# Hybrid adaLN block step: retention, spatial gating and feed-forward, prompt and samples

A Trainium2 kernel in Tile, and a series of changes to it. Each change is traced through the code, then its result is given.

The kernel keeps activations transposed, as 16 feature blocks of [128, 320] that hold 256 prompt columns and 64 sample columns, in one pool of `NSLOT` slots. The `w_in` projection runs over five chunks of k and adds 40 tiles into `z`; during the last chunk `after_tile` starts the spatial gate and the retention of each head pair, and the eight tiles of `G_ORDER` follow. Each product with `w_in`, `w_o`, `w_ff1` and `w_ff2` is three PE products of high and low F32R parts into PSUM, while the vector, scalar and GpSimd engines do elementwise work and the adaLN weights stream through `wp`. `w_o`, a residual with normalisation, and a feed-forward in four column groups finish `y`. Dependencies on tiles and slots, tracked from the order of the code, set waits between engines.

## The inputs

The reference program's inputs, by name, type and shape:

~~~text
x_prompt: float32 [1, 256, 2048]
x_sample: float32 [8, 8, 2048]
state_ret: float32 [1, 8, 8, 128, 128]
c_prompt: float32 [1, 2048]
c_sample: float32 [8, 2048]
w_ada: float32 [1, 2048, 12288]
b_ada: float32 [1, 12288]
g_pre_mix: float32 [1, 2048]
g_post_mix: float32 [1, 2048]
g_pre_ffn: float32 [1, 2048]
g_post_ffn: float32 [1, 2048]
w_in: float32 [1, 2048, 6144]
w_s: float32 [1, 8, 128, 128]
b_s: float32 [1, 8, 128]
ln_g: float32 [1, 1024]
ln_b: float32 [1, 1024]
w_o: float32 [1, 2048, 2048]
w_ff1: float32 [1, 2048, 8192]
w_ff2: float32 [1, 8192, 2048]
~~~

## The kernel

This version passes the check below.

~~~python
from contextlib import ExitStack
import numpy as np
import concourse.bass as bass
from concourse import mybir
from concourse._compat import with_exitstack
F32 = mybir.dt.float32
F32R = mybir.dt.float32r
AF = mybir.ActivationFunctionType
ALU = mybir.AluOpType
P = 128
D = 2048
KB = D // P
TP = 256
NB = 8
NS = 8
TS = NB * NS
T = TP + TS
H = 8
DK = 128
PAST = 2048
FF = 4 * D
NC_FF = 4
EPS = 1e-6
NSLOT = 104
NRAW = 4
NHALF = 3
EXTRA_LAST = 16
EXTRA_G = 1
EXTRA_O = 1
GATE_AT = 17
WL_POOL = 3
NPOOL = 4
NY_G = 4
CHUNKS = [1, 1, 2, 4, 8]
N_ORDER = [40 + i for i in range(8)]
for _h in range(8):
    N_ORDER += [_h, 8 + _h, 16 + _h]
U_ORDER = [32 + i for i in range(8)]
U_EARLY = True
if U_EARLY:
    N_ORDER += U_ORDER
    G_ORDER = [24 + i for i in range(8)]
else:
    G_ORDER = U_ORDER + [24 + i for i in range(8)]
ZT = len(N_ORDER)
def _per_piece(ci):
    return 8 if ci == 0 else 16 // CHUNKS[ci]
def _w_in_pieces():
    out, k0 = [], 0
    for ci, kc in enumerate(CHUNKS):
        nt = _per_piece(ci)
        for q in range(0, ZT, nt):
            out.append((list(range(k0, k0 + kc)), N_ORDER[q : q + nt]))
        k0 += kc
    return out + [(list(range(KB)), [t]) for t in G_ORDER]
def _ada_groups():
    pre, k0 = [], 0
    for kc in CHUNKS:
        if kc == 1:
            pre.append([KB + k0, k0])
        else:
            pre += [[KB + k, KB + k + 1, k, k + 1] for k in range(k0, k0 + kc, 2)]
        k0 += kc
    gt1 = [[2 * KB + 4 * q + j for j in range(4)] for q in range(4)]
    ffn = [[4 * KB + k, 4 * KB + k + 1, 3 * KB + k, 3 * KB + k + 1] for k in range(0, KB, 2)]
    gt2 = [[5 * KB + 4 * q + j for j in range(4)] for q in range(4)]
    return pre, gt1, ffn, gt2
@with_exitstack
def hybrid_step(ctx: ExitStack, tc, A, O):
    nc = tc.nc
    slots = ctx.enter_context(tc.tile_pool(name="slots", bufs=NSLOT))
    wp = ctx.enter_context(tc.tile_pool(name="wp", bufs=2))
    cp = ctx.enter_context(tc.tile_pool(name="cp", bufs=1))
    tp = ctx.enter_context(tc.tile_pool(name="tp", bufs=4))
    ps_acc = ctx.enter_context(tc.tile_pool(name="ps_acc", bufs=4, space=bass.MemoryType.PSUM))
    ps_ada = ctx.enter_context(tc.tile_pool(name="ps_ada", bufs=1, space=bass.MemoryType.PSUM))
    ps_sm = ctx.enter_context(tc.tile_pool(name="ps_sm", bufs=3, space=bass.MemoryType.PSUM))
    uid = [0]
    def nm(s):
        uid[0] += 1
        return f"{s}_{uid[0]}"
    def slot(s="z", dt=F32, shape=(P, T)):
        return slots.tile(list(shape), dt, tag="slot", name=nm(s))
    def small(s="sm"):
        return ps_sm.tile([P, 512], F32, tag="sm", name=nm(s))
    V, S, G, PE = nc.vector, nc.scalar, nc.gpsimd, nc.tensor
    def tt(out, a, b, op, eng=None):
        (eng or V).tensor_tensor(out=out, in0=a, in1=b, op=op)
    def sam(t):
        return t[:, TP:T].rearrange("p (b s) -> p b s", b=NB)
    def smod(m, f):
        return m[:, f, 1:9].unsqueeze(2).broadcast_to([P, NB, NS])
    eps = cp.tile([P, 1], F32, name="eps")
    V.memset(eps, EPS)
    cT = cp.tile([P, KB, 9], F32, name="cT")
    S.dma_start(cT, A["c"])
    csil = cp.tile([P, KB, 32], F32, name="csil")
    V.memset(csil, 0.0)
    S.activation(csil[:, :, 0:9], cT, AF.Silu)
    warm = cp.tile([P, 1], F32, name="warm")
    S.activation(warm, csil[:, 0, 0:1], AF.Abs_reciprocal_sqrt, bias=eps)
    vec = cp.tile([P, 160], F32, name="vec")
    S.dma_start(vec, A["vec"])
    cst = cp.tile([P, A["cst"].shape[1]], F32, name="cst")
    S.dma_start(cst, A["cst"])
    ident = cst[:, 0:128]
    ones = cst[:, 128:256]
    sel = cst[:, 384:416]
    sdec = cst[:, 272:288]
    crs = cst[:, 288:352].rearrange("p (h s) -> p h s", h=H)
    bm = cst[:, 352:384].rearrange("p (q b) -> p q b", q=4)
    bada = vec[:, 0:96]
    gvec = [vec[:, 96 + 16 * i : 112 + 16 * i] for i in range(4)]
    b1 = cp.tile([P, 96], F32, name="b1")
    V.tensor_scalar_add(b1, bada, 1.0)
    A1, SH1, G1, A2, SH2, G2 = [
        cp.tile([P, KB, 9], F32, name=n) for n in ("A1", "SH1", "G1", "A2", "SH2", "G2")
    ]
    mods = [SH1, A1, G1, SH2, A2, G2]
    def rsqrt_(out, var, n):
        y, a = [slot("rq") if n == T else tp.tile([P, n], F32, tag=f"rq{n}", name=nm("rq")) for _ in range(2)]
        S.activation(y, var, AF.Abs_reciprocal_sqrt, bias=eps)
        V.scalar_tensor_tensor(out=a, in0=y, scalar=-0.5, in1=y, op0=ALU.mult, op1=ALU.mult)
        V.scalar_tensor_tensor(out=a, in0=var, scalar=EPS, in1=a, op0=ALU.add, op1=ALU.mult)
        V.scalar_tensor_tensor(out=out, in0=a, scalar=1.5, in1=y, op0=ALU.add, op1=ALU.mult)
    def mean_part(pm, q, first, last):
        PE.matmul(pm[:, :T], ones, q, start=first, stop=last)
    def mean_rsqrt(parts, pm=None):
        if pm is None:
            pm = small("pm")
            for i, q in enumerate(parts):
                mean_part(pm, q, i == 0, i == len(parts) - 1)
        r = slot("r")
        rsqrt_(r, pm[:, :T], T)
        return r
    ada_piece = [0]
    def ada_group(feats):
        ncol = P * len(feats)
        nk = 2048 // ncol
        acc = None
        for pc in range(KB // nk):
            w = wp.tile([P, 2048], F32, tag="raw", bufs=NRAW, name=nm("adaw"))
            nc.sync.dma_start(w, A["w_ada"][ada_piece[0]])
            ada_piece[0] += 1
            if acc is None:
                acc = ps_ada.tile([P, 512], F32, tag="ada", name=nm("ada"))
            for k in range(nk):
                kb = pc * nk + k
                j = kb % 4
                PE.matmul(
                    acc[32 * j : 32 * j + 32, :ncol],
                    csil[:, kb, :],
                    w[:, k * ncol : (k + 1) * ncol],
                    start=kb < 4,
                    stop=kb >= KB - 4,
                    tile_position=(0, 32 * j),
                )
            if pc == KB // nk - 1:
                nf = len(feats)
                part = wp.tile([P, 512], F32, tag="part", name=nm("part"))
                V.transpose(part[:, :ncol], acc[:, :ncol])
                pv = part[:, :ncol].rearrange("p (i q r) -> p i q r", i=nf, q=4)
                pt = small("adaT")
                for q in range(4):
                    PE.matmul(pt[32 * q : 32 * q + 32, : 9 * nf], sel, pv[:, :, q, 0:9], start=True, stop=True, tile_position=(0, 32 * q))
                for i, f in enumerate(feats):
                    six, kb = f // KB, f % KB
                    src = pt[:, 9 * i : 9 * i + 9]
                    dst = mods[six][:, kb, :]
                    if six in (0, 3):
                        V.tensor_scalar(dst, src, bada[:, f : f + 1], None, op0=ALU.add)
                    else:
                        sc = (b1 if six in (1, 4) else bada)[:, f : f + 1]
                        gi = {1: 0, 2: 1, 4: 2, 5: 3}[six]
                        V.tensor_scalar(dst, src, sc, gvec[gi][:, kb : kb + 1], op0=ALU.add, op1=ALU.mult)
            yield
    def ada_seq(groups):
        for g in groups:
            yield from ada_group(g)
    def steps(it, n):
        for _ in range(n):
            next(it, None)
    def load_w(src, ncol=KB, eng=None):
        w = wp.tile([P, 2048], F32, tag="raw", bufs=NRAW, name=nm("raw"))
        nc.sync.dma_start(w[:, : P * ncol], src)
        blocks = []
        for c0 in range(0, ncol, 8):
            n = P * min(8, ncol - c0)
            wh = wp.tile([P, 1024], F32R, tag="wh", bufs=NHALF, name=nm("wh"))
            wl = wp.tile([P, 1024], F32R, tag="wl", bufs=NHALF, name=nm("wl"))
            r = w[:, P * c0 : P * c0 + n]
            S.copy(wh[:, :n], r)
            tt(wl[:, :n], r, wh[:, :n].bitcast(F32), ALU.subtract, eng)
            for i in range(0, n, P):
                blocks.append((wh[:, i : i + P], wl[:, i : i + P]))
        return blocks
    def mm3(acc, w, a, start, stop):
        wh, wl = w
        ah, al = a
        PE.matmul(acc[:, :T], wh, ah, start=start, stop=False)
        PE.matmul(acc[:, :T], wh, al, start=False, stop=False)
        PE.matmul(acc[:, :T], wl, ah, start=False, stop=stop)
    def new_acc():
        return ps_acc.tile([P, 512], F32, tag="acc", name=nm("acc"))
    def split(src, eng=None):
        hi, lo = slot("hi", F32R), slot("lo", F32R)
        S.copy(hi, src)
        tt(lo, src, hi.bitcast(F32), ALU.subtract, eng)
        return hi, lo
    def modulate(xt, r, Am, Sm, f, eng=None):
        t = slot("mt")
        V.scalar_tensor_tensor(out=t[:, :TP], in0=xt[:, :TP], scalar=Am[:, f, 0:1], in1=r[:, :TP], op0=ALU.mult, op1=ALU.mult)
        eng = eng or G
        tt(t[:, TP:], xt[:, TP:], r[:, TP:], ALU.mult, eng)
        tt(sam(t), sam(t), smod(Am, f), ALU.mult, eng)
        tt(sam(t), sam(t), smod(Sm, f), ALU.add, eng)
        hi, lo = slot("hi", F32R), slot("lo", F32R)
        S.activation(hi[:, :TP], t[:, :TP], AF.Identity, bias=Sm[:, f, 0:1])
        S.copy(hi[:, TP:], t[:, TP:])
        hb = hi.bitcast(F32)
        V.scalar_tensor_tensor(out=lo[:, :TP], in0=t[:, :TP], scalar=Sm[:, f, 0:1], in1=hb[:, :TP], op0=ALU.add, op1=ALU.subtract)
        tt(lo[:, TP:], t[:, TP:], hb[:, TP:], ALU.subtract)
        return hi, lo
    k0s = [sum(CHUNKS[:i]) for i in range(len(CHUNKS))]
    g_pre, g_gt1, g_ffn, g_gt2 = _ada_groups()
    ada_a, ada_b = ada_seq(g_pre), ada_seq(g_gt1 + g_ffn)
    ada_c = ada_seq(g_gt2)
    x = [slot("x") for _ in range(KB)]
    for i in range(KB):
        (G if i % 3 == 2 else nc.sync).dma_start(x[i], A["x"][i])
    sqx = []
    for i in range(KB):
        sq = slot("sq")
        if i % 2 == 0:
            S.activation(sq, x[i], AF.Square)
            sqx.append(sq)
        else:
            tt(sq, x[i], x[i], ALU.mult)
            tt(sqx[-1], sqx[-1], sq, ALU.add)
            if i % 4 == 3:
                tt(sqx[-2], sqx[-2], sqx[-1], ALU.add)
                sqx.pop()
    r1 = mean_rsqrt(sqx)
    steps(ada_a, 2 * CHUNKS[0])
    gateT = [None] * 8
    rope = {}
    sg = {}
    def sgu_loads():
        def ld(n, cols, src, rows=P):
            t = slot(n)
            nc.sync.dma_start(t[:rows, :cols], src)
            return t
        sg["lng"] = [ld("lng", 256, A["ln_g"][j].partition_broadcast(P)) for j in range(4)]
        sg["lnb"] = [ld("lnb", 256, A["ln_b"][j].partition_broadcast(P)) for j in range(4)]
        sg["tri"] = ld("tri", 192, A["tri"])
        sg["ws"] = [ld("ws", 256, A["w_s"][j]) for j in range(4)]
        sg["wss"] = [ld("wss", 256, A["w_ss"][j], TS) for j in range(2)]
        sg["bs"] = [ld("bs", 256, A["b_s"][j].partition_broadcast(P)) for j in range(4)]
        for n in ("cos", "sin"):
            rope[n] = ld(n, T, A[n])
    def sgu(vs):
        lng, lnb, tri = sg["lng"], sg["lnb"], sg["tri"]
        for j in range(4):
            w = sg["ws"][j][:, :256].rearrange("p (g t) -> p g t", g=2)
            tt(w, w, tri[:, :P].unsqueeze(1).broadcast_to([P, 2, P]), ALU.mult, G)
        for j in range(2):
            w = sg["wss"][j][:TS, :256].rearrange("p (g t) -> p g t", g=4)
            tt(w, w, tri[:TS, P : P + TS].unsqueeze(1).broadcast_to([TS, 4, TS]), ALU.mult, G)
        for j in range(8):
            S.activation(vs[j], vs[j], AF.Gelu_apprx_tanh)
        rows = [P, P, TS]
        gv = [[slot("gv") for _ in range(4)] for _ in range(3)]
        st = [tp.tile([P, 4, 6], F32, tag="st", name=nm("st")) for _ in range(3)]
        mv = cp.tile([P, 3, 2], F32, name="sgu_mv")
        V.memset(mv, 1.0)
        rs = cp.tile([P, 3], F32, name="sgu_rs")
        for t in range(3):
            n = rows[t]
            for j in range(4):
                pt = small("gvT")
                for e in range(2):
                    PE.transpose(pt[:n, P * e : P * (e + 1)], vs[2 * j + e][:, P * t : P * t + n], ident)
                S.copy(gv[t][j][:n, :256], pt[:n, :256])
                V.bn_stats(st[t][:n, j, :], gv[t][j][:n, :256])
            V.bn_aggr(mv[:n, t, :], st[t][:n])
        rsqrt_(rs, mv[:, :, 1], 3)
        for t in (2, 0, 1):
            n = rows[t]
            for j in range(4):
                g = gv[t][j][:n, :256]
                V.tensor_scalar(g, g, mv[:n, t, 0:1], rs[:n, t : t + 1], op0=ALU.subtract, op1=ALU.mult)
                tt(g, g, lng[j][:n, :256], ALU.mult, G)
                tt(g, g, lnb[j][:n, :256], ALU.add, G)
                if t == 2:
                    nc.sync.dma_start(O["v"][j], g)
        sg["gv"] = gv
    def sgu_gate():
        gv = sg.pop("gv")
        for j in range(4):
            ws, wss, bs = sg["ws"][j], sg["wss"][j // 2], sg["bs"][j]
            for e in range(2):
                pg = small("gate")
                cs = slice(P * e, P * (e + 1))
                for t in range(2):
                    PE.matmul(pg[:, P * t : P * (t + 1)], gv[t][j][:, cs], ws[:, cs], start=True, stop=True)
                PE.matmul(pg[:, TP:T], gv[2][j][:TS, cs], wss[:TS, TS * (2 * (j % 2) + e) : TS * (2 * (j % 2) + e + 1)], start=True, stop=True)
                gt = slot("gate")
                tt(gt[:, :TP].rearrange("p (c t) -> p c t", c=2), pg[:, :TP].rearrange("p (c t) -> p c t", c=2),
                   bs[:, cs].unsqueeze(1).broadcast_to([P, 2, P]), ALU.add)
                tt(sam(gt), pg[:, TP:T].rearrange("p (b s) -> p b s", b=NB),
                   bs[:, P * e : P * e + NS].unsqueeze(1).broadcast_to([P, NB, NS]), ALU.add)
                gateT[2 * j + e] = gt
    def rot(q):
        sw = slot("sw")
        S.copy(sw[0:64, :], q[64:128, :])
        S.copy(sw[64:128, :], q[0:64, :])
        tt(q, q, rope["cos"], ALU.mult)
        tt(sw, sw, rope["sin"], ALU.mult)
        tt(q, q, sw, ALU.add)
    oT = [None] * 8
    q_pad = [cp.tile([P, 272], F32, name=f"q_pad{i}") for i in range(2)]
    s_pad = [cp.tile([P, P], F32, name=f"s_pad{i}") for i in range(2)]
    for t in q_pad + s_pad:
        G.memset(t, 0.0)
    def ijs(a):
        return a.rearrange("p (i j s) -> p i j s", i=2, j=4)
    def rows_ijs(a):
        return a.rearrange("p (j c) -> p j c", j=4)[:, :, 0:16].rearrange("p j (i s) -> p i j s", i=2)
    def ret_pair(qkv, pr, o, mv):
        kts, vts = slot("kts"), slot("vts")
        os_ = slot("os")
        s0s, qs = [], []
        for e in range(2):
            h = 2 * pr + e
            q, k, v = qkv[e]
            rot(q)
            rot(k)
            s0 = [slot("s0") for _ in range(4)]
            for i in range(4):
                nc.sync.dma_start(s0[i][:, :256], A["s0"][h, i])
            dm = slot("dm")
            nc.sync.dma_start(dm, A["dmask"][h])
            rw = slice(64 * e, 64 * e + 64)
            c0 = TP if e == 0 else TP - 64
            nr = 64 if e == 0 else 128
            pv = small("pv")
            for t in range(2):
                PE.transpose(pv[:, P * t : P * (t + 1)], v[:, P * t : P * (t + 1)], ident)
            PE.transpose(pv[:nr, 256:384], v[:, c0:T], ident)
            vt = slot("vt")
            V.tensor_copy(vt[:, :256], pv[:, :256])
            V.tensor_copy(vts[rw, :128], pv[rw, 256:384])
            pk = small("pk")
            for t in range(2):
                PE.transpose(pk[:, P * t : P * (t + 1)], k[:, P * t : P * (t + 1)], ident)
            PE.transpose(pk[:nr, 256:384], k[:, c0:T], ident)
            kt = slot("kt")
            for t in range(2):
                S.activation(kt[:, P * t : P * (t + 1)], pk[:, P * t : P * (t + 1)], AF.Copy, scale=sdec[:, 2 * h + t : 2 * h + t + 1])
            S.copy(kts[rw, :128], pk[rw, 256:384])
            sc = small("sc")
            PE.matmul(sc[:, 0:256], k[:, 0:128], q[:, 0:256], start=True, stop=True)
            PE.matmul(sc[:, 256:384], k[:, 128:256], q[:, 128:256], start=True, stop=True)
            PE.matmul(sc[:nr, 384:448], k[:, c0:T], q[:, TP:T], start=True, stop=True)
            sT, sT1, sp = slot("sT"), slot("sT1"), s_pad[pr % 2]
            tt(sT[:, :256], sc[:, :256], dm[:, :256], ALU.mult)
            tt(sT1[:, :128], sc[:, 256:384], dm[:, :128], ALU.mult)
            tt(rows_ijs(sp[rw, :]), ijs(sc[rw, 384:448]), ijs(dm[rw, TP:T]), ALU.mult)
            qp = q_pad[e]
            tt(qp[:].rearrange("p (i r) -> p i r", i=2)[:, :, 0:128].rearrange("p i (j c) -> p i j c", j=4)[:, :, :, 0:8],
               ijs(q[:, TP:T]), crs[:, h, :].unsqueeze(1).unsqueeze(1).broadcast_to([P, 2, 4, NS]), ALU.mult)
            po = small("po")
            PE.matmul(po[:, 0:128], sT[:, 0:128], vt[:, 0:128], start=True, stop=True)
            PE.matmul(po[:, 128:256], sT[:, 128:256], vt[:, 0:128], start=True, stop=False)
            PE.matmul(po[:, 128:256], sT1[:, 0:128], vt[:, 128:256], start=False, stop=True)
            PE.matmul(po[:, 256:384], sp[rw, :], vts[rw, :128], start=True, stop=False)
            for i in range(2):
                for j in range(4):
                    b = 4 * i + j
                    PE.matmul(po[32 * j : 32 * j + 32, 256:384], qp[:, 128 * i + 32 * j : 128 * i + 32 * j + 32],
                              s0[b // 2][:, P * (b % 2) : P * (b % 2) + P], start=False, stop=i == 1, tile_position=(0, 32 * j))
            later.append((h, kt, vt))
            o[h] = slot("o")
            S.copy(o[h][:, :256], po[:, :256])
            S.copy(os_[:, P * e : P * (e + 1)], po[:, 256:384])
            s6 = tp.tile([P, 3, 6], F32, tag="st6", name=nm("st6"))
            m_ = mv[:, h % 4]
            for t in range(2):
                V.bn_stats(s6[:, t, :], o[h][:, P * t : P * (t + 1)])
                V.bn_aggr(m_[:, t, :], s6[:, t, :])
            V.bn_stats(s6[:, 2, :], os_[:, P * e : P * (e + 1)])
            V.bn_aggr(m_[:, 2, :], s6[:, 2, :])
            s0s.append(s0)
        for i in range(4):
            ve = slot("ve")
            tt(ve[:, :256].rearrange("p (b e) -> p b e", b=2), vts[:, :128].unsqueeze(1).broadcast_to([P, 2, P]),
               bm[:, pr, 2 * i : 2 * i + 2].unsqueeze(2).broadcast_to([P, 2, P]), ALU.mult, G)
            pns = [small("pn") for _ in range(2)]
            for e in range(2):
                rw = slice(64 * e, 64 * e + 64)
                PE.matmul(pns[e][:, :256], kts[rw, :128], ve[rw, :256], start=True, stop=True)
            for e in range(2):
                h = 2 * pr + e
                g8 = float((1.0 - 2.0 ** (-5.0 - h)) ** NS)
                sb = s0s[e][i][:, :256]
                V.scalar_tensor_tensor(out=sb, in0=sb, scalar=g8, in1=pns[e][:, :256], op0=ALU.mult, op1=ALU.add)
                nc.sync.dma_start(O["ss"][h, i], sb)
        return os_
    later = []
    def prompt_state():
        h, kt, vt = later.pop(0)
        pp = small("pp")
        for t in range(2):
            PE.matmul(pp[:, :P], kt[:, P * t : P * (t + 1)], vt[:, P * t : P * (t + 1)], start=t == 0, stop=t == 1)
        st = slot("stp")
        S.copy(st[:, :P], pp[:, :P])
        nc.sync.dma_start(O["sp"][h], st[:, :P])
    def ret_norm(hs, o, oss, mv):
        rs = tp.tile([P, 12], F32, tag="rs12", name=nm("rs12"))
        rsqrt_(rs, mv[:].rearrange("p h t c -> p (h t) c")[:, :, 1], 12)
        for h in hs:
            os_ = oss[(h % 4) // 2]
            pt = small("oT")
            for t in range(3):
                src = o[h][:, P * t : P * (t + 1)] if t < 2 else os_[:, P * (h % 2) : P * (h % 2) + P]
                i = 3 * (h % 4) + t
                V.tensor_scalar(src, src, mv[:, h % 4, t, 0:1], rs[:, i : i + 1], op0=ALU.subtract, op1=ALU.mult)
                PE.transpose(pt[:, P * t : P * (t + 1)], src, ident)
            ot = slot("oT")
            S.copy(ot[:, :TP], pt[:, :TP])
            V.tensor_copy(ijs(ot[:, TP:]), rows_ijs(pt[:, 256:384]))
            oT[h] = ot
    z = {}
    hx = []
    pend = {"o": {}, "oss": [], "mv": None}
    mix = [None] * KB
    def mix_u(j, src):
        a = slot("act")
        S.activation(a, src, AF.Gelu_apprx_tanh)
        tt(a, a, gateT[j], ALU.mult)
        mix[8 + j] = split(a)
    def mix_g(j, src):
        a = slot("act")
        S.activation(a, src, AF.Silu)
        tt(a, a, oT[j], ALU.mult)
        mix[j] = split(a)
    def after_tile(ti):
        if ti == 7:
            sgu([z.pop(t) for t in N_ORDER[:8]])
        elif ti == GATE_AT:
            sgu_gate()
        elif ti >= 32:
            mix_u(ti - 32, z.pop(N_ORDER[ti]))
        elif ti > 7 and (ti - 8) % 6 == 5:
            pr = (ti - 8) // 6
            qkv = [[z.pop(c * 8 + 2 * pr + e) for c in range(3)] for e in range(2)]
            if pr % 2 == 0:
                pend["o"], pend["oss"] = {}, []
                pend["mv"] = tp.tile([P, 4, 3, 2], F32, tag="mv", bufs=2, name=nm("mv"))
            pend["oss"].append(ret_pair(qkv, pr, pend["o"], pend["mv"]))
            if pr % 2 == 1:
                ret_norm([2 * pr - 2, 2 * pr - 1, 2 * pr, 2 * pr + 1], pend["o"], pend["oss"], pend["mv"])
    pieces = _w_in_pieces()
    offs = [0]
    for ks, ts_ in pieces:
        offs.append(offs[-1] + P * P * len(ks) * len(ts_))
    def w_in_piece(i):
        ks, ts_ = pieces[i]
        n = len(ks) * len(ts_)
        return load_w(A["w_in"][offs[i] : offs[i + 1]].rearrange("(p c) -> p c", p=P), n, G if i < WL_POOL else V)
    piece = 0
    for ci, kc in enumerate(CHUNKS):
        k0 = k0s[ci]
        last = ci == len(CHUNKS) - 1
        for k in range(k0, k0 + kc):
            hx.append(modulate(x[k], r1, A1, SH1, k, V if ci == 0 else G))
        if last:
            sgu_loads()
        nt = _per_piece(ci)
        npc = -(-ZT // nt)
        extra = 2 * CHUNKS[ci + 1] if not last else EXTRA_LAST
        done = 0
        for g in range(npc):
            w = w_in_piece(piece)
            piece += 1
            want = extra * (g + 1) // npc
            steps(ada_b if last else ada_a, want - done)
            done = want
            for t in range(min(nt, ZT - g * nt)):
                ti = g * nt + t
                f = N_ORDER[ti]
                acc = new_acc()
                for k in range(kc):
                    mm3(acc, w[t * kc + k], hx[k0 + k], k == 0, k == kc - 1)
                if ci == 0:
                    z[f] = slot("z")
                    if ti % 3 == 2:
                        V.tensor_copy(z[f], acc[:, :T])
                    else:
                        S.copy(z[f], acc[:, :T])
                elif kc == 1 and ti % 2 == 0:
                    tmp = slot("zt")
                    S.copy(tmp, acc[:, :T])
                    tt(z[f], z[f], tmp, ALU.add, G)
                else:
                    tt(z[f], z[f], acc[:, :T], ALU.add)
                if last:
                    after_tile(ti)
    for gi, f in enumerate(G_ORDER):
        w = w_in_piece(piece)
        piece += 1
        steps(ada_b, EXTRA_G)
        acc = new_acc()
        for k in range(KB):
            mm3(acc, w[k], hx[k], k == 0, k == KB - 1)
        (mix_u if f >= 32 else mix_g)(f % 8, acc[:, :T])
    def project(name, base, n, act, order, first4, extra, done, w0=None):
        m = 0
        while m < n:
            if m == 0 and first4:
                accs = [new_acc() for _ in range(4)]
                for pc in range(4):
                    w = w0 if w0 and pc == 0 else load_w(A[name][base + pc])
                    extra()
                    for kk in range(4):
                        k = order[4 * pc + kk]
                        for i in range(4):
                            mm3(accs[i], w[4 * kk + i], act[k], pc == 0 and kk == 0, pc == 3 and kk == 3)
                for i in range(4):
                    done(i, accs[i])
                m = 4
                continue
            w = load_w(A[name][base + m])
            extra()
            acc = new_acc()
            for i in range(KB):
                k = order[i]
                mm3(acc, w[k], act[k], i == 0, i == KB - 1)
            done(m, acc)
            m += 1
    xs = [None] * KB
    gm = [None] * KB
    sums = {}
    def add_sq(key, src, final):
        sq = slot("sq")
        S.activation(sq, src, AF.Square)
        if key not in sums:
            sums[key] = [sq]
        elif final:
            sums[key].append(sq)
        else:
            tt(sums[key][0], sums[key][0], sq, ALU.add, G)
    def scale_by(src, Gm, f):
        t = slot("gm")
        V.tensor_scalar(t[:, :TP], src[:, :TP], Gm[:, f, 0:1], None, op0=ALU.mult)
        tt(sam(t), src[:, TP:T].rearrange("p (b s) -> p b s", b=NB), smod(Gm, f), ALU.mult)
        return t
    def done_o(m, acc):
        add_sq("m", acc[:, :T], m == KB - 1)
        gm[m] = scale_by(acc, G1, m)
        xs[m] = slot("x")
        nc.sync.dma_start(xs[m], A["x"][m])
    ks_o = list(range(8, 16)) + list(range(8))
    nat = list(range(KB))
    project("w_o", 0, KB, mix, ks_o, True, lambda: steps(ada_b, EXTRA_O), done_o)
    w0 = load_w(A["w_ff1"][0])
    rm = mean_rsqrt(sums["m"])
    x1 = xs
    pm1 = small("pm")
    for f in list(range(KB - NPOOL, KB)) + list(range(KB - NPOOL)):
        e = V if f < KB - NPOOL else G
        tt(gm[f], gm[f], rm, ALU.mult, e)
        tt(xs[f], xs[f], gm[f], ALU.add, e)
        if e is G:
            tt(gm[f], x1[f], x1[f], ALU.mult, G)
        else:
            S.activation(gm[f], x1[f], AF.Square)
            if f % 4 == 3:
                steps(ada_b, 1)
            if f % 3 == 2:
                for _ in range(2):
                    prompt_state()
    while later:
        prompt_state()
    for f in range(KB):
        mean_part(pm1, gm[f], f == 0, f == KB - 1)
    r2 = mean_rsqrt(None, pm1)
    steps(ada_b, 100)
    h2 = [modulate(x1[f], r2, A2, SH2, f) for f in range(KB)]
    facc = [None] * KB
    for c in range(NC_FF):
        act = [None] * KB
        def done_1(m, acc):
            rl, a = slot("rl"), slot("a")
            S.activation(rl, acc[:, :T], AF.Relu)
            tt(a, rl, rl, ALU.mult, G)
            act[m] = split(a)
        project("w_ff1", 16 * c, KB, h2, nat, c == 0, lambda: steps(ada_c, 1) if c < 2 else None, done_1, w0 if c == 0 else None)
        def done_2(m, acc):
            if c == 0:
                facc[m] = slot("f")
                S.copy(facc[m], acc[:, :T])
                return
            tt(facc[m], facc[m], acc[:, :T], ALU.add)
            if c == NC_FF - 1:
                add_sq("f", facc[m], m == KB - 1)
                facc[m] = scale_by(facc[m], G2, m)
        project("w_ff2", 16 * c, KB, act, nat, False, lambda: None, done_2)
    rf = mean_rsqrt(sums["f"])
    for f in list(range(KB - NY_G, KB)) + list(range(KB - NY_G)):
        e = G if f >= KB - NY_G else V
        tt(facc[f], facc[f], rf, ALU.mult, e)
        tt(facc[f], facc[f], x1[f], ALU.add, e)
        (S if f % 2 else nc.sync).dma_start(O["y"][f], facc[f])
def _consts():
    f4 = np.float32
    inv = f4(1.0) / (10000.0 ** (np.arange(0, DK, 2) / DK)).astype(f4)
    pos = np.concatenate([np.arange(TP), np.tile(PAST + np.arange(NS), NB)]).astype(f4)
    ang = (inv[:, None] * pos[None, :]).astype(f4)
    cos = np.concatenate([np.cos(ang)] * 2, 0).astype(f4)
    sin = np.concatenate([-np.sin(ang), np.sin(ang)], 0).astype(f4)
    gam = 1.0 - 2.0 ** (-5.0 - np.arange(H, dtype=np.float64))
    sc = DK ** -0.5
    dm = np.zeros((H, P, T))
    m, n = np.arange(P)[:, None], np.arange(TP)[None, :]
    sb, ss = np.divmod(np.arange(TS), NS)
    same = (sb[:, None] == sb[None, :]) & (ss[None, :] >= ss[:, None])
    for h in range(H):
        dm[h, :, :TP] = np.where(n >= m, gam[h] ** np.maximum(n - m, 0), 0.0) * sc
        blk = np.where(same, gam[h] ** np.maximum(ss[None, :] - ss[:, None], 0), 0.0) * sc
        dm[h, :TS, TP:] = blk
        dm[h, TS:, TP:] = blk
    cst = np.zeros((P, 416))
    cst[:, 0:128] = np.eye(P)
    cst[:, 128:256] = 1.0 / D
    cst[:, 384:416] = np.tile(np.eye(32), (4, 1))
    for h in range(H):
        for t in range(2):
            cst[:, 272 + 2 * h + t] = gam[h] ** (TP - 1 - (P * t + np.arange(P))) * sc
        cst[:, 288 + 8 * h : 296 + 8 * h] = gam[h] ** (np.arange(NS) + 1.0)
    for pr in range(4):
        for b in range(NB):
            for e in range(2):
                col = np.where(sb == b, gam[2 * pr + e] ** (NS - 1.0 - ss), 0.0) * sc
                cst[64 * e : 64 * e + 64, 352 + 8 * pr + b] = col
    tri = np.zeros((P, 192))
    tri[:, :P] = np.arange(P)[None, :] >= np.arange(P)[:, None]
    tri[:TS, P:] = same
    return {"cos": cos, "sin": sin, "dmask": dm.astype(f4), "cst": cst.astype(f4), "tri": tri.astype(f4)}
def _layout(i):
    g = {k: np.asarray(v) for k, v in i.items()}
    f = np.ascontiguousarray
    r = _consts()
    x = np.concatenate([g["x_prompt"].reshape(TP, D), g["x_sample"].reshape(TS, D)], 0)
    r["x"] = f(x.T).reshape(KB, P, T)
    c = np.concatenate([g["c_prompt"].reshape(1, D), g["c_sample"].reshape(NB, D)], 0)
    r["c"] = f(c.T.reshape(KB, P, 9).transpose(1, 0, 2))
    vecs = [g["b_ada"], g["g_pre_mix"], g["g_post_mix"], g["g_pre_ffn"], g["g_post_ffn"]]
    r["vec"] = f(np.concatenate([v.reshape(-1, P) for v in vecs], 0).T)
    r["ln_g"] = f(g["ln_g"].reshape(4, 256))
    r["ln_b"] = f(g["ln_b"].reshape(4, 256))
    ws = g["w_s"][0]
    r["w_s"] = f(ws.transpose(2, 0, 1).reshape(P, 4, 256).transpose(1, 0, 2))
    wss = np.tile(ws[:, :NS, :NS].transpose(2, 0, 1), (NB, 1, NB))
    r["w_ss"] = f(wss.reshape(TS, 2, 256).transpose(1, 0, 2))
    r["b_s"] = f(g["b_s"].reshape(4, 256))
    s0 = g["state_ret"][0].reshape(4, 2, H, DK, DK)
    r["s0"] = f(s0.transpose(2, 0, 3, 1, 4).reshape(H, 4, P, 256))
    wa = g["w_ada"][0].reshape(KB, P, 96, P)
    out = []
    for gr in sum(_ada_groups(), []):
        nk = 16 // len(gr)
        blk = wa[:, :, gr, :].reshape(KB // nk, nk, P, len(gr) * P)
        out.append(blk.transpose(0, 2, 1, 3).reshape(KB // nk, P, 2048))
    r["w_ada"] = f(np.concatenate(out, 0))
    wi = g["w_in"][0].reshape(KB, P, 48, P)
    out = []
    for ks, ts_ in _w_in_pieces():
        out.append(wi[ks][:, :, ts_, :].transpose(1, 2, 0, 3).reshape(-1))
    r["w_in"] = f(np.concatenate(out, 0))
    def full(w, order, first4):
        k, n = w.shape
        w4 = w.reshape(KB, P, n // P, P)
        out = w4.transpose(2, 1, 0, 3).reshape(n // P, P, 2048).copy()
        if first4:
            for pc in range(4):
                ks = order[4 * pc : 4 * pc + 4]
                out[pc] = w4[ks][:, :, :4, :].transpose(1, 0, 2, 3).reshape(P, 2048)
        return out
    nat = list(range(KB))
    r["w_o"] = f(full(g["w_o"][0], list(range(8, 16)) + list(range(8)), True))
    r["w_ff1"] = f(full(g["w_ff1"][0], nat, True))
    w2 = g["w_ff2"][0]
    r["w_ff2"] = f(np.concatenate([full(w2[D * c : D * (c + 1)], nat, False) for c in range(NC_FF)], 0))
    return r
_OUTS = {
    "y": (KB, P, T),
    "sp": (H, P, P),
    "ss": (H, 4, P, 256),
    "v": (4, TS, 256),
}
def kernel(**inputs):
    import concourse.bacc as _bacc
    import concourse.tile as _tile
    from concourse.bass_utils import run_bass_kernel_spmd as _run
    nc = _bacc.Bacc("TRN2", target_bir_lowering=False, num_devices=1)
    arrays, A, O = {}, {}, {}
    for name, a in _layout(inputs).items():
        arrays[f"in_{name}_dram"] = a
        A[name] = nc.dram_tensor(f"in_{name}_dram", a.shape, mybir.dt.from_np(a.dtype), kind="ExternalInput").ap()
    for name, shape in _OUTS.items():
        O[name] = nc.dram_tensor(f"out_{name}_dram", shape, F32, kind="ExternalOutput").ap()
    with _tile.TileContext(nc) as tc:
        hybrid_step(tc, A, O)
    r = _run(nc, [arrays], core_ids=[0])
    o = {k: np.asarray(r.results[0][f"out_{k}_dram"]) for k in _OUTS}
    y = o["y"].reshape(D, T).T
    yp = np.ascontiguousarray(y[:TP]).reshape(1, TP, D)
    ys = np.ascontiguousarray(y[TP:]).reshape(NB, NS, D)
    sp = o["sp"].reshape(1, 1, H, DK, DK)
    ss = o["ss"].reshape(H, 4, P, 2, P).transpose(1, 3, 0, 2, 4).reshape(1, NB, H, DK, DK)
    v = o["v"].transpose(1, 0, 2).reshape(1, NB, NS, 1024)
    return yp, ys, np.ascontiguousarray(sp), np.ascontiguousarray(ss), np.ascontiguousarray(v)
~~~

## The check

Each version is built for the chip and then run in the instruction-level simulator with its race detector on. The run must end, and the outputs must be finite and agree with the reference within bounds. A version can fail by a data race (a PSUM bank conflict among them), a semaphore race, a deadlock, NaN or inf, wrong values, a read of memory that it has not written, or a refusal by the build. The simulator fills memory that was never written with NaN and refuses most reads of bytes that still belong to an earlier tile. Tile gives a tile its slot at its first write; tiles of one tag take their slots in the order in which the code first writes them, while other ready work may be reordered; a deadlock over slots is found when the kernel is built.

## Change 1, to the kernel above

~~~diff
--- before.py
+++ after.py
@@ -1,3 +1,4 @@
+import math
 from contextlib import ExitStack
 import numpy as np
 import concourse.bass as bass
@@ -29,7 +30,8 @@
 EXTRA_O = 1
 GATE_AT = 17
 WL_POOL = 3
-NPOOL = 4
+NPOOL = 5
+NY_PE = 0
 NY_G = 4
 CHUNKS = [1, 1, 2, 4, 8]
 N_ORDER = [40 + i for i in range(8)]
@@ -84,6 +86,7 @@
     def small(s="sm"):
         return ps_sm.tile([P, 512], F32, tag="sm", name=nm(s))
     V, S, G, PE = nc.vector, nc.scalar, nc.gpsimd, nc.tensor
+    ROT, LNB = V, G
     def tt(out, a, b, op, eng=None):
         (eng or V).tensor_tensor(out=out, in0=a, in1=b, op=op)
     def sam(t):
@@ -290,7 +293,7 @@
                 g = gv[t][j][:n, :256]
                 V.tensor_scalar(g, g, mv[:n, t, 0:1], rs[:n, t : t + 1], op0=ALU.subtract, op1=ALU.mult)
                 tt(g, g, lng[j][:n, :256], ALU.mult, G)
-                tt(g, g, lnb[j][:n, :256], ALU.add, G)
+                tt(g, g, lnb[j][:n, :256], ALU.add, LNB)
                 if t == 2:
                     nc.sync.dma_start(O["v"][j], g)
         sg["gv"] = gv
@@ -315,7 +318,7 @@
         S.copy(sw[0:64, :], q[64:128, :])
         S.copy(sw[64:128, :], q[0:64, :])
         tt(q, q, rope["cos"], ALU.mult)
-        tt(sw, sw, rope["sin"], ALU.mult)
+        tt(sw, sw, rope["sin"], ALU.mult, ROT)
         tt(q, q, sw, ALU.add)
     oT = [None] * 8
     q_pad = [cp.tile([P, 272], F32, name=f"q_pad{i}") for i in range(2)]
@@ -498,7 +501,7 @@
                         V.tensor_copy(z[f], acc[:, :T])
                     else:
                         S.copy(z[f], acc[:, :T])
-                elif kc == 1 and ti % 2 == 0:
+                elif kc <= 2 and ti % 2 == 0:
                     tmp = slot("zt")
                     S.copy(tmp, acc[:, :T])
                     tt(z[f], z[f], tmp, ALU.add, G)
@@ -580,8 +583,6 @@
             if f % 3 == 2:
                 for _ in range(2):
                     prompt_state()
-    while later:
-        prompt_state()
     for f in range(KB):
         mean_part(pm1, gm[f], f == 0, f == KB - 1)
     r2 = mean_rsqrt(None, pm1)
@@ -607,11 +608,20 @@
                 facc[m] = scale_by(facc[m], G2, m)
         project("w_ff2", 16 * c, KB, act, nat, False, lambda: None, done_2)
     rf = mean_rsqrt(sums["f"])
+    sums_pe = {}
+    for f in range(NY_PE):
+        sums_pe[f] = new_acc() if f < 4 else small("y")
+        PE.matmul(sums_pe[f][:, :T], ident, x1[f], start=True, stop=False)
     for f in list(range(KB - NY_G, KB)) + list(range(KB - NY_G)):
         e = G if f >= KB - NY_G else V
         tt(facc[f], facc[f], rf, ALU.mult, e)
-        tt(facc[f], facc[f], x1[f], ALU.add, e)
-        (S if f % 2 else nc.sync).dma_start(O["y"][f], facc[f])
+        if f in sums_pe:
+            PE.matmul(sums_pe[f][:, :T], ident, facc[f], start=False, stop=True)
+            S.copy(x1[f], sums_pe[f][:, :T])
+            nc.sync.dma_start(O["y"][f], x1[f])
+        else:
+            tt(facc[f], facc[f], x1[f], ALU.add, e)
+            (S if f % 2 else nc.sync).dma_start(O["y"][f], facc[f])
 def _consts():
     f4 = np.float32
     inv = f4(1.0) / (10000.0 ** (np.arange(0, DK, 2) / DK)).astype(f4)
~~~

This change adds engine aliases and an unused-by-default PE path for `y`, raises `NPOOL` to 5, widens the `zt` path to `kc <= 2`, and drops the `while later` loop. Two things are to be checked: whether the calls left in the `x1` loop empty `later` so that every head of `O["sp"]` is written, and whether the extra `zt` tiles find slots within `NSLOT`.

`later.append((h, kt, vt))` runs for two heads in each of four pairs, so `later` holds eight entries, heads 0 to 7, when the `x1` loop starts. `prompt_state` pops one entry from the front and is the only code that writes `O["sp"][h]`. The calls left stand under `if f % 3 == 2:`, in the branch where `e` is `V`, two for each hit. With `NPOOL = 5` that branch covers `f` from 0 to 10, and the condition holds at 2, 5 and 8. Six calls serve heads 0 to 5. Heads 6 and 7 stay in `later`, and no line drains them.

In the `kc = 2` chunk the live slots are 40 for `z`, eight for `hx`, one for `r1` and twelve for `x[4]` to `x[15]`, which is 61. Even `ti` adds 20 `zt` tiles, 81 of 104 if all were held together, so slots suffice.

`O["sp"][6]` and `O["sp"][7]` therefore stay unwritten memory, which the simulator fills with NaN.

Verdict: it produces NaN or inf.

Result: the version produced NaN or inf.

~~~text
output 0 (1, 256, 2048): relative error 1.857e-06 (under 2e-2 is asked for); farthest at (0, 108, 1964): 372.5699768066406 for 372.5712890625
output 1 (8, 8, 2048): relative error 1.440e-06 (under 2e-2 is asked for); farthest at (3, 6, 804): -2.278003692626953 for -2.278759002685547
output 2 (1, 1, 8, 128, 128): relative error nan (under 2e-2 is asked for); farthest at (0, 0, 6, 0, 0): nan for 1.595679521560669; 32768 of 131072 elements are not finite
output 3 (1, 8, 8, 128, 128): relative error 7.997e-07 (under 2e-2 is asked for); farthest at (0, 4, 2, 106, 13): 3.8888912200927734 for 3.888895034790039
output 4 (1, 8, 8, 1024): relative error 7.791e-07 (under 2e-2 is asked for); farthest at (0, 5, 4, 496): 113.12366485595703 for 113.1231460571289
~~~

## Change 2, to the kernel above

~~~diff
--- before.py
+++ after.py
@@ -1,3 +1,4 @@
+import math
 from contextlib import ExitStack
 import numpy as np
 import concourse.bass as bass
@@ -24,13 +25,12 @@
 NSLOT = 104
 NRAW = 4
 NHALF = 3
-EXTRA_LAST = 16
+EXTRA_LAST = 14
 EXTRA_G = 1
 EXTRA_O = 1
-GATE_AT = 17
-WL_POOL = 3
+GATE_AT = 14
+WL_POOL = 2
 NPOOL = 4
-NY_G = 4
 CHUNKS = [1, 1, 2, 4, 8]
 N_ORDER = [40 + i for i in range(8)]
 for _h in range(8):
@@ -84,6 +84,7 @@
     def small(s="sm"):
         return ps_sm.tile([P, 512], F32, tag="sm", name=nm(s))
     V, S, G, PE = nc.vector, nc.scalar, nc.gpsimd, nc.tensor
+    ROT, LNB = V, G
     def tt(out, a, b, op, eng=None):
         (eng or V).tensor_tensor(out=out, in0=a, in1=b, op=op)
     def sam(t):
@@ -290,7 +291,7 @@
                 g = gv[t][j][:n, :256]
                 V.tensor_scalar(g, g, mv[:n, t, 0:1], rs[:n, t : t + 1], op0=ALU.subtract, op1=ALU.mult)
                 tt(g, g, lng[j][:n, :256], ALU.mult, G)
-                tt(g, g, lnb[j][:n, :256], ALU.add, G)
+                tt(g, g, lnb[j][:n, :256], ALU.add, LNB)
                 if t == 2:
                     nc.sync.dma_start(O["v"][j], g)
         sg["gv"] = gv
@@ -315,7 +316,7 @@
         S.copy(sw[0:64, :], q[64:128, :])
         S.copy(sw[64:128, :], q[0:64, :])
         tt(q, q, rope["cos"], ALU.mult)
-        tt(sw, sw, rope["sin"], ALU.mult)
+        tt(sw, sw, rope["sin"], ALU.mult, ROT)
         tt(q, q, sw, ALU.add)
     oT = [None] * 8
     q_pad = [cp.tile([P, 272], F32, name=f"q_pad{i}") for i in range(2)]
@@ -328,6 +329,7 @@
         return a.rearrange("p (j c) -> p j c", j=4)[:, :, 0:16].rearrange("p j (i s) -> p i j s", i=2)
     def ret_pair(qkv, pr, o, mv):
         kts, vts = slot("kts"), slot("vts")
+        outp = slot("stp")
         os_ = slot("os")
         s0s, qs = [], []
         for e in range(2):
@@ -379,7 +381,10 @@
                     b = 4 * i + j
                     PE.matmul(po[32 * j : 32 * j + 32, 256:384], qp[:, 128 * i + 32 * j : 128 * i + 32 * j + 32],
                               s0[b // 2][:, P * (b % 2) : P * (b % 2) + P], start=False, stop=i == 1, tile_position=(0, 32 * j))
-            later.append((h, kt, vt))
+            pp = small("pp")
+            for t in range(2):
+                PE.matmul(pp[:, :P], kt[:, P * t : P * (t + 1)], vt[:, P * t : P * (t + 1)], start=t == 0, stop=t == 1)
+            S.copy(outp[:, P * e : P * (e + 1)], pp[:, :P])
             o[h] = slot("o")
             S.copy(o[h][:, :256], po[:, :256])
             S.copy(os_[:, P * e : P * (e + 1)], po[:, 256:384])
@@ -391,6 +396,7 @@
             V.bn_stats(s6[:, 2, :], os_[:, P * e : P * (e + 1)])
             V.bn_aggr(m_[:, 2, :], s6[:, 2, :])
             s0s.append(s0)
+        nc.sync.dma_start(O["sp"][pr], outp[:, :256])
         for i in range(4):
             ve = slot("ve")
             tt(ve[:, :256].rearrange("p (b e) -> p b e", b=2), vts[:, :128].unsqueeze(1).broadcast_to([P, 2, P]),
@@ -406,15 +412,6 @@
                 V.scalar_tensor_tensor(out=sb, in0=sb, scalar=g8, in1=pns[e][:, :256], op0=ALU.mult, op1=ALU.add)
                 nc.sync.dma_start(O["ss"][h, i], sb)
         return os_
-    later = []
-    def prompt_state():
-        h, kt, vt = later.pop(0)
-        pp = small("pp")
-        for t in range(2):
-            PE.matmul(pp[:, :P], kt[:, P * t : P * (t + 1)], vt[:, P * t : P * (t + 1)], start=t == 0, stop=t == 1)
-        st = slot("stp")
-        S.copy(st[:, :P], pp[:, :P])
-        nc.sync.dma_start(O["sp"][h], st[:, :P])
     def ret_norm(hs, o, oss, mv):
         rs = tp.tile([P, 12], F32, tag="rs12", name=nm("rs12"))
         rsqrt_(rs, mv[:].rearrange("p h t c -> p (h t) c")[:, :, 1], 12)
@@ -498,7 +495,7 @@
                         V.tensor_copy(z[f], acc[:, :T])
                     else:
                         S.copy(z[f], acc[:, :T])
-                elif kc == 1 and ti % 2 == 0:
+                elif kc <= 2 and ti % 2 == 0:
                     tmp = slot("zt")
                     S.copy(tmp, acc[:, :T])
                     tt(z[f], z[f], tmp, ALU.add, G)
@@ -577,11 +574,6 @@
             S.activation(gm[f], x1[f], AF.Square)
             if f % 4 == 3:
                 steps(ada_b, 1)
-            if f % 3 == 2:
-                for _ in range(2):
-                    prompt_state()
-    while later:
-        prompt_state()
     for f in range(KB):
         mean_part(pm1, gm[f], f == 0, f == KB - 1)
     r2 = mean_rsqrt(None, pm1)
@@ -607,11 +599,11 @@
                 facc[m] = scale_by(facc[m], G2, m)
         project("w_ff2", 16 * c, KB, act, nat, False, lambda: None, done_2)
     rf = mean_rsqrt(sums["f"])
-    for f in list(range(KB - NY_G, KB)) + list(range(KB - NY_G)):
-        e = G if f >= KB - NY_G else V
+    for f in range(KB):
+        e = G if f % 3 == 2 else V
         tt(facc[f], facc[f], rf, ALU.mult, e)
         tt(facc[f], facc[f], x1[f], ALU.add, e)
-        (S if f % 2 else nc.sync).dma_start(O["y"][f], facc[f])
+        nc.sync.dma_start(O["y"][f], facc[f])
 def _consts():
     f4 = np.float32
     inv = f4(1.0) / (10000.0 ** (np.arange(0, DK, 2) / DK)).astype(f4)
@@ -695,7 +687,7 @@
     return r
 _OUTS = {
     "y": (KB, P, T),
-    "sp": (H, P, P),
+    "sp": (4, P, 256),
     "ss": (H, 4, P, 256),
     "v": (4, TS, 256),
 }
@@ -717,7 +709,7 @@
     y = o["y"].reshape(D, T).T
     yp = np.ascontiguousarray(y[:TP]).reshape(1, TP, D)
     ys = np.ascontiguousarray(y[TP:]).reshape(NB, NS, D)
-    sp = o["sp"].reshape(1, 1, H, DK, DK)
+    sp = o["sp"].reshape(4, P, 2, P).transpose(0, 2, 1, 3).reshape(1, 1, H, DK, DK)
     ss = o["ss"].reshape(H, 4, P, 2, P).transpose(1, 3, 0, 2, 4).reshape(1, NB, H, DK, DK)
     v = o["v"].transpose(1, 0, 2).reshape(1, NB, NS, 1024)
     return yp, ys, np.ascontiguousarray(sp), np.ascontiguousarray(ss), np.ascontiguousarray(v)
~~~

This change computes each prompt state inside `ret_pair`, stores `sp` by head pair, and retunes `EXTRA_LAST`, `GATE_AT`, `WL_POOL` and the engine split. Two things are to be checked: whether the tiles live in `ret_pair`, now including `outp`, fit in `NSLOT` slots with `sgu_gate` at `GATE_AT = 14`, and whether the host's transpose of `sp` matches the columns written to `outp`.

When `sgu` runs, 32 `hx`, 40 `z` and 21 loaded tiles are live; `tri` goes after its last multiply, leaving 92. Eight `gv` tiles make 100 and `gv[2][0]` 101, and from there each `t == 2` step gives back two `vs` tiles. With `lng` and `lnb` gone, 88 remain for the first `ret_pair` at `ti` 13, gate inputs included.

The first head adds two `sw`, four `s0`, `dm`, `vt`, `vts`, `kt`, `kts`, `sT`, `sT1`, `outp`, `o` and `os_`: 16 tiles, 104 with no release. Its `q`, `k`, `v` and seven temporaries then go, since `pp` now reads `kt` and `vt` at once, leaving 94. The second head adds 12, and its two `sw` go inside `rot`, so 104 suffice. The four `ve` come after that head's own `q`, `k`, `v` and temporaries go, at 100 or fewer. After the gate at `ti` 14 the load is smaller. With `EXTRA_LAST = 14`, 26 steps of `ada_b` still come before the first `done_o`, and the first 16 write `G1`.

`outp[:, P * e : P * (e + 1)]` holds head `2 * pr + e`, rows dk, columns dv. `reshape(4, P, 2, P)` names the axes pair, dk, e, dv, and `transpose(0, 2, 1, 3)` gives pair, e, dk, dv, which is head order.

Verdict: it passes the check.

Result: the version passed the check.

## Change 3, to the kernel above

~~~diff
--- before.py
+++ after.py
@@ -1,3 +1,4 @@
+import math
 from contextlib import ExitStack
 import numpy as np
 import concourse.bass as bass
@@ -30,6 +31,7 @@
 GATE_AT = 17
 WL_POOL = 3
 NPOOL = 4
+NY_PE = 0
 NY_G = 4
 CHUNKS = [1, 1, 2, 4, 8]
 N_ORDER = [40 + i for i in range(8)]
@@ -84,6 +86,7 @@
     def small(s="sm"):
         return ps_sm.tile([P, 512], F32, tag="sm", name=nm(s))
     V, S, G, PE = nc.vector, nc.scalar, nc.gpsimd, nc.tensor
+    ROT, LNB = V, G
     def tt(out, a, b, op, eng=None):
         (eng or V).tensor_tensor(out=out, in0=a, in1=b, op=op)
     def sam(t):
@@ -290,7 +293,7 @@
                 g = gv[t][j][:n, :256]
                 V.tensor_scalar(g, g, mv[:n, t, 0:1], rs[:n, t : t + 1], op0=ALU.subtract, op1=ALU.mult)
                 tt(g, g, lng[j][:n, :256], ALU.mult, G)
-                tt(g, g, lnb[j][:n, :256], ALU.add, G)
+                tt(g, g, lnb[j][:n, :256], ALU.add, LNB)
                 if t == 2:
                     nc.sync.dma_start(O["v"][j], g)
         sg["gv"] = gv
@@ -315,7 +318,7 @@
         S.copy(sw[0:64, :], q[64:128, :])
         S.copy(sw[64:128, :], q[0:64, :])
         tt(q, q, rope["cos"], ALU.mult)
-        tt(sw, sw, rope["sin"], ALU.mult)
+        tt(sw, sw, rope["sin"], ALU.mult, ROT)
         tt(q, q, sw, ALU.add)
     oT = [None] * 8
     q_pad = [cp.tile([P, 272], F32, name=f"q_pad{i}") for i in range(2)]
@@ -498,7 +501,7 @@
                         V.tensor_copy(z[f], acc[:, :T])
                     else:
                         S.copy(z[f], acc[:, :T])
-                elif kc == 1 and ti % 2 == 0:
+                elif kc <= 2 and ti % 2 == 0:
                     tmp = slot("zt")
                     S.copy(tmp, acc[:, :T])
                     tt(z[f], z[f], tmp, ALU.add, G)
@@ -607,6 +610,10 @@
                 facc[m] = scale_by(facc[m], G2, m)
         project("w_ff2", 16 * c, KB, act, nat, False, lambda: None, done_2)
     rf = mean_rsqrt(sums["f"])
+    sums_pe = {}
+    for f in range(NY_PE):
+        sums_pe[f] = new_acc() if f < 4 else small("y")
+        PE.matmul(sums_pe[f][:, :T], ident, x1[f], start=True, stop=False)
     for f in list(range(KB - NY_G, KB)) + list(range(KB - NY_G)):
         e = G if f >= KB - NY_G else V
         tt(facc[f], facc[f], rf, ALU.mult, e)
~~~

This change adds the aliases `ROT` and `LNB`, extends the `zt` path to `kc <= 2`, and adds a `sums_pe` loop over `range(NY_PE)` with `NY_PE = 0`. Two things are to be checked: whether the added `zt` tiles find slots while each partial sum enters `z[f]` exactly once, and whether the `sums_pe` loop leaves no accumulation group open and no PSUM tile held.

`if ci == 0` takes the first chunk, so `kc <= 2` newly covers only the chunk with `kc = 2`, where five pieces of eight tiles visit each of the 40 `ti` once. Even `ti` runs `S.copy(tmp, acc[:, :T])` and then `tt(z[f], z[f], tmp, ALU.add, G)`; odd `ti` adds `acc` on `V`. The branches exclude each other, so `z[f]` gains the sum once. `G` reads SBUF only, as the Trainium skill, page "PSUM — Partial Sum Buffer", demands of GpSimd.

Live there are 40 `z`, eight `hx`, one `r1` and twelve `x` tiles: 61. Twenty `zt` tiles make 81 of 104 even if none were released, and each goes after its add, which needs no further slot.

With `NY_PE = 0` the loop is over `range(0)`. No `new_acc` or `small("y")` is called and no matmul with `start=True` is issued, so no PSUM tile or group stays open. The final loop still adds `x1[f]` by `tt`. `ROT` is `V`, the default of `tt`, and `LNB` is `G`, the engine that line already named.

Verdict: it passes the check.

Result: the version passed the check.

## Change 4, on top of change 2

~~~diff
--- before.py
+++ after.py
@@ -22,7 +22,7 @@
 FF = 4 * D
 NC_FF = 4
 EPS = 1e-6
-NSLOT = 104
+NSLOT = 120
 NRAW = 4
 NHALF = 3
 EXTRA_LAST = 14
@@ -412,6 +412,15 @@
                 V.scalar_tensor_tensor(out=sb, in0=sb, scalar=g8, in1=pns[e][:, :256], op0=ALU.mult, op1=ALU.add)
                 nc.sync.dma_start(O["ss"][h, i], sb)
         return os_
+    later = []
+    def prompt_state():
+        h, kt, vt = later.pop(0)
+        pp = small("pp")
+        for t in range(2):
+            PE.matmul(pp[:, :P], kt[:, P * t : P * (t + 1)], vt[:, P * t : P * (t + 1)], start=t == 0, stop=t == 1)
+        st = slot("stp")
+        S.copy(st[:, :P], pp[:, :P])
+        nc.sync.dma_start(O["sp"][h], st[:, :P])
     def ret_norm(hs, o, oss, mv):
         rs = tp.tile([P, 12], F32, tag="rs12", name=nm("rs12"))
         rsqrt_(rs, mv[:].rearrange("p h t c -> p (h t) c")[:, :, 1], 12)
~~~

This change raises `NSLOT` from 104 to 120 and defines `later` and `prompt_state` again beside the state code already in `ret_pair`. Two things are to be checked: whether nothing calls `prompt_state`, whose store indexes `O["sp"]` by head, so that `sp` keeps its pair layout, and whether the larger `slots` pool fits in the usable SBUF of a partition beside `wp`, `cp` and `tp`.

In the version it starts from, `ret_pair` copies each `pp` into `outp` and issues `nc.sync.dma_start(O["sp"][pr], outp[:, :256])`, once for each of four pairs. The added block defines `later = []` and `prompt_state`, whose body would store by head. No line appends to `later`, and neither the `x1` loop nor any other place calls `prompt_state`. Its body never executes, so `sp` keeps its four entries of [128, 256] and the host's transpose still fits.

A `slot` tile is 320 F32 elements, 1280 bytes per partition. With `NSLOT = 120` the pool takes 120 × 1280 bytes, which is 150 KiB. `wp` needs 4 × 8 KiB for `raw`, 2 × 2 KiB for `part` and 3 × 4 KiB each for `wh` and `wl`, together 60 KiB. The Trainium skill, page "SBUF — State Buffer", puts the usable space at about 208 KiB per partition once the 16 KiB scratch is taken from 224.

The two pools alone ask for 210 KiB. `wp` is entered right after `slots` and finds about 58 KiB, so the build refuses it before `cp` and `tp` are placed.

Verdict: the build refuses it.

Result: the version was refused by the build.

~~~text
ValueError: Not enough space for pool "wp" with 60 kb per partition, max_allocated=0 in MemoryType.SB. There was 57.84375 kb per partition left
  Pool allocated at kernel.py:72
  line 715, in kernel: hybrid_step(tc, A, O)
~~~
